# A change to a kernel

A Trainium2 kernel in raw Bass. Each change is traced through the code before it is run; then its result is given, and at the end why.

## The inputs

From the reference program:

~~~python
D_MODEL = 1024
BATCH = 1
SEQ = 512
DEPTH = 2
PLE_DIM = 256
N_EVEN = (DEPTH + 1) // 2
N_ODD = DEPTH // 2
DA_HEADS = 4
DA_HEAD_DIM = 64
DA_V_DIM = 2 * DA_HEAD_DIM
DA_QK_WIDTH = DA_HEADS * 2 * DA_HEAD_DIM
DA_WIDTH = DA_HEADS * DA_V_DIM
HG_HEADS = 4
HG_KDIM = 128
HG_VDIM = 128
HG_KWIDTH = HG_HEADS * HG_KDIM
HG_WIDTH = HG_HEADS * HG_VDIM
HG_CHUNK = 64
DL_HEADS = 16
DL_HEAD_DIM = D_MODEL // DL_HEADS
DL_PAIRS = ((128, 1), (512, 4), (2048, 16))
FFN_DIM = 4 * D_MODEL
ROPE_THETA = 500000.0
ROT_DIM = 64 // 4
ALPHA = (2 * DEPTH) ** 0.25
BETA = (8 * DEPTH) ** -0.25
LN_EPS = 1e-5
Q_BLOCK = 128
DEPTH_2 = 1
GRID_W = 64
N_MEM = 256
EPS = 1e-6
ATT_HEADS = 8
ATT_KV_HEADS = 2
ATT_HEAD_DIM = 64
ATT_WIDTH = ATT_HEADS * ATT_HEAD_DIM
KV_WIDTH = ATT_KV_HEADS * ATT_HEAD_DIM
ROPE_THETA_2 = 10000.0
SGU_GROUPS = 4
SGU_WIDTH = 512
SGU_GROUP_CH = SGU_WIDTH // SGU_GROUPS
SGU_CHUNK = 128
IN_COLS = ATT_WIDTH + 2 * KV_WIDTH + 2 * SGU_WIDTH + 2 * D_MODEL
TOP_K = 2
def setup_inputs(seed=0):
    out = dict(first_inputs(seed))
    for name, value in second_inputs(seed + 1).items():
        if name != "x":
            out[name + "_2"] = value
    return out
def setup_inputs(seed=0):
    import zlib
    import numpy as np
    out = dict(_drawn_inputs(seed))
    spreads = {}
    factors = {'da_lambda': 7.727,
     'da_subln_g': 7.756,
     'hg_lb_logits': 8.0,
     'hg_norm_g': 7.515,
     'ple_norm_g': 3.038,
     'g_q_2': 8.0,
     'g_k_2': 5.934,
     'sgu_ln_b_2': 5.336,
     'g_cross_2': 3.749,
     'g_mem_2': 2.675,
     'b_rg_2': 35.388,
     'b_re_2': 39.403}
    for name, (base, spread) in spreads.items():
        noise = np.random.default_rng([zlib.crc32(name.encode()), seed]).standard_normal(out[name].shape)
        drawn = base * np.exp(spread * noise) if base else spread * noise
        out[name] = __import__('jax').numpy.asarray(drawn.astype(out[name].dtype))
    for name, factor in factors.items():
        out[name] = (out[name] * factor).astype(out[name].dtype)
    return out
~~~

## The kernel

This version passes the check below. Parts that the changes do not touch are left out, as marked.

~~~python
import numpy as np
import concourse.bass as bass
from concourse import mybir
from contextlib import ExitStack
F32 = mybir.dt.float32
F32R = mybir.dt.float32r
U32 = mybir.dt.uint32
ACT = mybir.ActivationFunctionType
ALU = mybir.AluOpType
AX = mybir.AxisListType
P = 128
S = 512
NT = S // P
D = 1024
# ... lines 15 to 22 left out
HALF = 512
SLOTS = 4
PIECE = 1024
LOOK = 3
HG_CHUNK = 64
NEG = -1e30
C_IDENT = 0
C_CAUSAL = C_IDENT + P
# ... lines 31 to 36 left out
C_ALL = C_SIN2 + NT * 32
SLOT_TILES = 2 * S // P + N_EXPERTS - 1
ALL_TILES = 24
# ... lines 40 to 56 left out
def shape_constants():
    c = np.zeros((P, C_ALL), np.float32)
    p = np.arange(P)
    c[:, C_IDENT:C_IDENT + P] = np.eye(P)
    dist = (3 - np.arange(S)[None, :] // P) * P + p[:, None] - np.arange(S)[None, :] % P
    c[:, C_CAUSAL:C_CAUSAL + S] = np.where(dist >= 0, 0.0, NEG)
# ... lines 63 to 75 left out
        c[:, at:at + NT * n] = table.reshape(NT, P, n).transpose(1, 0, 2).reshape(P, NT * n)
    return c
class Group:
    def __init__(self, name, srcs, form, lhs, chunk0=0, kc=2, width=HALF, banks=4, toks=S, ready=None):
# ... lines 80 to 85 stand in the diff
        self.groups, self.n_pieces, self.n_banks, self.done, self.freed = [], 0, 0, [], []
    def place(self, body, trips=1):
        dn, db = sum(len(g.srcs) for g in body), sum(g.banks for g in body)
        first = True
# ... lines 90 to 103 left out
    def seal(self):
        count = {}
        for g in self.groups:
            count[g.release] = count.get(g.release, 0) + g.banks
# ... lines 108 to 118 left out
class Steps:
    def __init__(self, eng, sem):
        self.eng, self.sem, self.n, self.i, self.stride = eng, sem, 0, None, 0
    def mark(self, ins):
        self.n += 1
        ins.then_inc(self.sem, 1)
        return self.n
    def wait(self, n=None):
        self.eng.wait_ge(self.sem, at(self.n if n is None else n, self.stride, self.i))
    def do(self, ins):
        self.mark(ins)
        self.wait()
# ... lines 131 to 135 left out
def bass_two_blocks(nc, t, consts, route_consts, tokens, slot_y, out):
    ctx = ExitStack()
    with ctx:
# ... lines 139 to 141 left out
        def sem(name):
            if name not in sems:
                sems[name] = ctx.enter_context(nc.semaphore(name.replace(".", "_")))
            return sems[name]
# ... lines 146 to 151 left out
        X = sb("X", [P, NT, D])
        cst = sb("cst", [P, C_ALL])
# ... lines 154 to 183 left out
        bank = [ctx.enter_context(nc.psum_tensor(f"bank{b}", [P, HALF], F32)) for b in range(8)]
# ... lines 185 to 191 left out
        ident = cst[:, C_IDENT:C_IDENT + P]
# ... lines 193 to 214 left out
        mv = stat[:, 48:56].rearrange("p (t a) -> p t a", t=NT)
        sd = stat[:, 64:96]
        rs = stat[:, 96:128]
# ... lines 218 to 225 left out
        m0_hg = plan.place([
# ... lines 227 to 229 left out
        HID = 8
        NQ = FFN // (HID * P)
# ... lines 232 to 251 left out
        tail0 = tail_groups(0, t["ev_w_out"][0], 0)
        m1_qk = plan.place([tok(f"qk{c}", w_in1, c * HALF) for c in range(4)])
        m1_v = plan.place([tok(f"v{c}", w_in1, 2 * D + c * HALF) for c in range(2)])
        tail1 = tail_groups(1, t["od_w_out"][0], NQ * HID)
        m2_su, m2_sv = plan.place([tok("su", w_in2, 768), tok("sv", w_in2, 1280)])
# ... lines 257 to 261 left out
        m2_out = plan.place([tok(f"wo{c}", t["w_out_2"][0], c * HALF) for c in range(2)])
# ... lines 263 to 288 left out
        def used(n, i, dn, trips=2):
# ... lines 290 to 293 left out
            name2, after = plan.done[n + 2 * dn]
            assert name == name1 == name2 and after - nxt == nxt - base > 0
            return sem(name), at(base, nxt - base, i)
        def freed(k, dg, i):
# ... lines 298 to 301 left out
            name2, after = plan.freed[k + 2 * dg]
# ... lines 303 to 311 left out
        DMID, DEND, EB, QD, KD, KE = (area(12288 + 512 * k, S) for k in range(6))
        KET, AM, QA, QB = (area(12288 + 512 * k, S) for k in range(6, 10))
        STATE = area(4096, 8, P)
# ... lines 315 to 329 left out
        GA, GB = area(0, NT, D), area(4096, NT, D)
# ... lines 331 to 339 left out
        tr = Count()
        for name, k in (("x", 8), ("mix0", 8), ("ln1_0", 8), ("p0", 2), ("ln2_0", 8), ("x1", 8),
                        ("ln1_1", 8), ("p1", 2), ("ln2_1", 8), ("m2", 8), ("sgu", 4), ("merged", 8),
                        ("cross", 8), ("mem", 8), ("moe", 8)):
            tr.add(name, k)
        src = Count()
        for name in ("mix0", "ln1_0", "ln2_0", "x1", "ln1_1", "ln2_1", "x2", "m2", "sgu", "merged",
# ... lines 347 to 359 left out
        def toks_of(tile):
            return slice(tile * P, (tile + 1) * P)
        def rows_of(half):
            return slice(half * 64, half * 64 + 64)
        def strip(start, tile):
            lo = (NT - 1 - tile) * P
            return cst[:, start + lo:start + S]
        diff_units = [unit(d_qt[rows_of(c), h, toks_of(i)], d_kt[rows_of(c), h, 0:(i + 1) * P], (i + 1) * P,
                           strip(C_CAUSAL, i), [d_v[:, k, h * P:(h + 1) * P] for k in range(i + 1)], (h, i, c))
                      for h in range(4) for i in range(NT) for c in range(2)]
        dilated_units = [unit(l_qt[rows_of(c), hp, toks_of(i)], l_kt[rows_of(c), hp, 0:(i + 1) * P], (i + 1) * P,
# ... lines 371 to 374 left out
        gqa_units = [unit(g_qt[rows_of(c), hp, toks_of(i)], g_kt[rows_of(c), hp // 2, :], S, None,
# ... lines 376 to 378 left out
        cross_units = [unit(c_qt[:, h, toks_of(i)], c_kt[:, h, :], N_MEM, None,
                            [c_vt[:, k, h * P:(h + 1) * P] for k in range(2)], c_ot[:, h % 2, i, :])
                       for h in range(4) for i in range(NT)]
        tr_chunks = {"p0": 2, "p1": 2, "sgu": 4}
# ... lines 383 to 388 stand in the diff
            return v.rearrange("(o n) -> o n", o=1).partition_broadcast(P) if len(v.shape) == 1 else v
        slots_y = slot_y.rearrange("(t p) d -> t p d", p=P)
        def of_tile(step, base, t_, i):
            return at(step * t_ + base, 2 * step, i)
# ... lines 393 to 395 left out
        def _(sp):
            def load(g, i=None):
                for j, piece in enumerate(g.srcs):
# ... lines 399 to 401 left out
                    dst = w_raw[:, n % SLOTS, :].rearrange("p (c n) -> p c n", c=g.kc)
                    sp.dma_start(dst, piece(i)).then_inc(w_loaded[n % SLOTS], 16)
            for g in (*m0_hg, m0_q, m0_k, m0_v):
# ... lines 405 to 414 left out
            tail(tail0)
            for g in (*m1_qk, *m1_v):
                load(g)
            tail(tail1)
            for g in (m2_su, m2_sv, m2_q, m2_kv, *m2_gates, *m2_att, *m2_sgu, *m2_out, c_q, c_k, c_v, *c_o):
                load(g)
            for i in range(NT):
                sp.wait_ge(sem("src_ready"), src.start["moe"] + i + 1)
# ... lines 423 to 427 left out
            def load_pieces(g, expert, i=None):
                for j, piece in enumerate(g.srcs):
# ... lines 430 to 432 left out
                    dst = w_raw[:, n % SLOTS, :].rearrange("p (c n) -> p c n", c=2)
                    sp.dma_start(dst, src_ap).then_inc(w_loaded[n % SLOTS], 16)
# ... lines 435 to 454 left out
            for i in range(NT):
                sp.wait_ge(sem("src_ready"), src.start["final"] + i + 1)
                sp.dma_start(out_v[i], X[:, i, :]).then_inc(sem("stored"), 16)
            sp.wait_ge(sem("stored"), 16 * NT)
        @block.gpsimd
        def _(pool):
            def load(dst, src_ap, name, **kw):
                pool.dma_start(dst, src_ap, **kw).then_inc(sem(name), 16)
# ... lines 463 to 475 left out
            def tail(layer, free_sem, free_at):
# ... lines 477 to 481 left out
                pool.wait_ge(sem("src_ready"), src.start[f"ln1_{layer}"] + NT)
                load(GAIN[0], row(t["ln2_g"][layer]), "gain_a")
                load(GAIN[1], row(t["ln2_b"][layer]), "gain_a")
            tail(0, "src_ready", src.start["mix0"] + NT)
            tail(1, "ot_lo", ot.start["gqa"])
            pool.wait_ge(sem("src_ready"), src.start["x2"] + NT)
# ... lines 488 to 490 left out
            pool.wait_ge(sem("src_ready"), src.start["m2"] + NT)
# ... lines 492 to 513 left out
            for i in range(NT):
                for k in range(2):
                    pool.indirect_dma_start(back[:, i, k, :], None, slot_y,
                                            bass.IndirectOffsetOnAxis(slot_of[:, k, i:i + 1], 0))\
                        .then_inc(sem(f"back{i}"), 16)
# ... lines 519 to 528 stand in the diff
                    return
                act.wait_ge(w_loaded[n % SLOTS], at(16 * (n // SLOTS + 1), 16 * dn // SLOTS, i))
                if n >= SLOTS:
                    act.wait_ge(*used(n - SLOTS, i, dn))
                nc.scalar.copy(w_h[:, n % SLOTS, :], w_raw[:, n % SLOTS, :]).then_inc(sem("w_hi"), 1)
            def split_for(g, i=None):
                for j in range(len(g.srcs)):
                    if i is not None or g.n + LOOK + j < first_expert_piece or g.n >= first_expert_piece:
                        split(g.n + LOOK + j, i, g.dn)
# ... lines 538 to 544 stand in the diff
                    nc.scalar.activation(dst[:, c, :], bank[qt_bank[name] + c][:, :], ACT.Copy, scale=scale)\
                        .then_inc(sem("qt_copied"), 1)
            def attention(name, units, probs, pt, ot_dst=None):
                u0, n = un.start[name], len(units)
                per = n // ot_chunks.get(name, 1)
                def exps(k):
# ... lines 551 to 560 left out
                    nc.scalar.activation(probs[:, k % 2, 0:w["keys"]], src_ap, ACT.Exp, scale=scale,
                                         bias=neg_max[:, k % 4:k % 4 + 1],
                                         accum_out=row_sum[:, k % 4:k % 4 + 1]).then_inc(sem("at_prob"), 1)
                def copy_pt(k):
# ... lines 565 to 568 left out
                    nc.scalar.copy(pt[:, k % 2, 0:w["keys"]], bank[2 + k % 2][:, 0:w["keys"]])\
                        .then_inc(sem("at_ptcopy"), 1)
                def out_chunk(hp):
                    act.wait_ge(sem("ot_done"), ot.start[name] + hp + 1)
                    nc.scalar.copy(ot_dst[0][:, hp, :], bank[6 + hp % 2][:, :]).then_inc(sem("ot_hi"), 1)
# ... lines 574 to 580 left out
            def root(name, dst, src_ap, scale, bias):
                act.wait_ge(sem(name + ".stat"), 1)
                nc.scalar.activation(dst, src_ap, ACT.Sqrt, bias=bias, scale=scale).then_inc(sem(name + ".root"), 1)
            def square_sums(name, src_v, tiles, waits, junk=JUNK):
                for i in range(tiles):
                    for s_, v_ in waits(i):
                        act.wait_ge(s_, v_)
                    if i:
                        own.wait()
                    own.mark(nc.scalar.activation(junk, src_v[:, i, :], ACT.Square, accum_out=ms[:, i:i + 1]))
                own.wait()
# ... lines 592 to 594 left out
            def tail(layer, groups):
# ... lines 596 to 601 left out
                nc.scalar.activation(sd[:, 0:NT], mv[:, :, 1], ACT.Sqrt, bias=eps1).then_inc(sem(f"ln1_{layer}.root"), 1)
                for i in range(NT):
                    act.wait_ge(sem("src_ready"), src.start[f"ln1_{layer}"] + i + 1)
                    nc.scalar.activation(Y[:, i, :], X[:, i, :], ACT.Copy, scale=ALPHA).then_inc(sem(f"y_{layer}"), 1)
                transposed(f"ln1_{layer}", XT)
                hid0 = layer * NQ * HID
                with act.Fori(0, NQ) as i:
                    own.enter(i, 2 * 2 * 4)
                    for g in ffn:
# ... lines 611 to 613 left out
                        for m in range(4):
# ... lines 615 to 621 left out
                            nc.scalar.copy(ht_h[:, h, :], slot).then_inc(sem("hid_hi"), 1)
# ... lines 623 to 627 left out
                nc.scalar.activation(sd[:, 4:4 + NT], mv[:, :, 1], ACT.Sqrt, bias=eps1).then_inc(sem(f"ln2_{layer}.root"), 1)
# ... lines 629 to 673 left out
            for k, g in enumerate(seq):
                split_for(g)
                if 1 <= k <= 4:
                    dst = l_qt if k <= 2 else l_kt
# ... lines 678 to 681 left out
            square_sums("m2", X, NT, lambda i: [(sem("src_ready"), src.start["x2"] + i + 1)])
# ... lines 683 to 697 left out
            nc.scalar.copy(ws_t.rearrange("p g q -> p (g q)"), bank[7][:, :]).then_inc(sem("ws_t"), 1)
            transposed("sgu", HT)
            attention("gqa", gqa_units, g_p, g_pt, HT)
            for k, g in enumerate(m2_gates):
                split_for(g)
                dst = GA if k < 2 else GB
# ... lines 704 to 712 left out
            square_sums("cross", X, NT, lambda i: [(sem("bank_free"), plan.freed[m2_out[1].g][1] - 3 + i)])
            transposed("cross", XT)
            act.wait_ge(sem("src_ready"), src.start["cross"] + NT)
# ... lines 716 to 727 left out
            square_sums("moe", X, NT, lambda i: [(sem("bank_free"), plan.freed[c_o[1].g][1] - 3 + i)],
# ... lines 729 to 731 left out
            nc.scalar.copy(rt_h[:, :, :], rt_raw[:, :, :]).then_inc(sem("rt_hi"), 1)
            act.wait_ge(sem("rt_mm"), 1)
            nc.scalar.copy(gated[0:20, :], bank[7][0:20, :]).then_inc(sem("rt_rows"), 1)
# ... lines 735 to 755 left out
            def store(t_, i=None):
                act.wait_ge(sem("m_out"), of_tile(2, 2, t_, i))
                dst = slots_y[t_] if i is None else slots_y[bass.ds(2 * i + t_, 1)].rearrange("o p d -> (o p) d")
                act.dma_start(dst, slot_out[:, t_ % 2, :]).then_inc(moved("y_stored", t_, i)[0], 16)
# ... lines 760 to 792 left out
            for i in range(NT):
                act.wait_ge(sem("final_x"), i + 1)
                if i:
                    own.wait()
                own.do(nc.scalar.activation(w_raw[:, 0, :], X[:, i, :], ACT.Square, accum_out=ms[:, i:i + 1]))
                nc.scalar.activation(sd[:, i:i + 1], ms[:, i:i + 1], ACT.Sqrt, bias=eps2, scale=1.0 / D)\
                    .then_inc(sem("final_root"), 1)
        @block.vector
        def _(dve):
            own = Steps(dve, sem("dve_step"))
            V = nc.vector
            def tell(sem_, n=1):
                own.wait()
                dve.sem_inc(sem_, n)
            def split(n, i, dn):
# ... lines 808 to 810 left out
                s_ = n % SLOTS
                V.tensor_tensor(w_l[:, s_, :], w_raw[:, s_, :], w_h[:, s_, :].bitcast(F32), ALU.subtract)\
# ... lines 813 to 816 left out
                        split(g.n + LOOK + j, i, g.dn)
            def full(g, k, i=None):
                dve.wait_ge(sem("bank_full"), at(g.b + k + 1, g.db, i))
                return bank[4 * (g.g % 2) + k]
            def transposed(name, dst, toks=S):
# ... lines 822 to 828 stand in the diff
                    V.tensor_copy(dst[:, i, cols], full(g, i)[:, 0:g.width]).then_inc(sem("bank_free"), 1)
            def layer_norm_stats(name, src_v, halves):
                for i in range(NT):
                    for a in range(halves):
                        own.mark(V.bn_stats(bn[:, i, a, :], src_v[:, i, a * HALF:(a + 1) * HALF]))
                own.wait()
                for i in range(NT):
                    own.mark(V.bn_aggr(mv[:, i, :], bn[:, i, 0:halves, :].rearrange("p a s -> p (a s)")))
                own.wait()
                tell(sem(name + ".stat"))
            def layer_norm_apply(name, src_v, dst, gain, bias, sd_ap):
# ... lines 840 to 854 stand in the diff
                for i in range(tiles):
                    V.scalar_tensor_tensor(dst[:, i, :], src_v[:, i, :], rs[:, 8 + i:9 + i], gain,
                                           ALU.mult, ALU.mult).then_inc(sem(signal), 1)
            def head_norm(name, v, sq, gain, factor, other, heads, width):
                own.do(V.tensor_tensor(sq, v, v, ALU.mult))
                own.do(V.tensor_reduce(ms[:, 0:heads], sq, AX.X, ALU.add))
                tell(sem(name + ".stat"))
                dve.wait_ge(sem(name + ".root"), 1)
                own.do(V.reciprocal(rs[:, 0:heads], sd[:, 0:heads]))
                own.do(V.tensor_tensor(v, v, rs[:, 0:heads].unsqueeze(2).to_broadcast([P, heads, width]), ALU.mult))
                own.do(V.scalar_tensor_tensor(v, v, factor, gain.unsqueeze(1).to_broadcast([P, heads, width]),
# ... lines 866 to 868 left out
            def rotate(x1, x2, c, s, shape, temps, out1, out2, name):
                c, s = c.to_broadcast(shape), s.to_broadcast(shape)
                for tmp, a, b in zip(temps, (x1, x2, x1, x2), (c, s, s, c)):
                    own.mark(V.tensor_tensor(tmp, a, b, ALU.mult))
                own.wait()
                for (o1, o2) in zip(out1, out2):
                    own.mark(V.tensor_tensor(o1, temps[0], temps[1], ALU.subtract))
                    own.mark(V.tensor_tensor(o2, temps[2], temps[3], ALU.add))
                own.wait()
            def rope_heads(g, stage, tmp0, last):
# ... lines 879 to 883 left out
                x1, x2 = v[:, :, :, 0:8], v[:, :, :, 8:16]
                temps = [area(tmp0 + 256 * k, NT, 8, 8) for k in range(4)]
                rotate(x1, x2, cos1.unsqueeze(2), sin1.unsqueeze(2), [P, NT, 8, 8], temps, [x1], [x2], None)
                tell(sem("roped"))
            def attention(name, units, probs, finish, ot_src=None, ot_dst=None):
                u0, n = un.start[name], len(units)
                per = n // ot_chunks.get(name, 1)
                def row_max(k):
# ... lines 892 to 894 left out
                    if w["mask"] is None:
                        V.tensor_reduce(nm, bank[k % 2][:, 0:w["keys"]], AX.X, ALU.max, negate=True)\
# ... lines 897 to 910 left out
                for k in range(n + OT_LAG + 1):
# ... lines 912 to 915 left out
                    if ot_dst is not None and k >= OT_LAG and (k - OT_LAG) % per == per - 1:
                        hp = (k - OT_LAG) // per
                        dve.wait_ge(sem("ot_hi"), ot.start[name] + hp + 1)
                        V.tensor_tensor(ot_dst[1][:, hp, :], bank[6 + hp % 2][:, :],
                                        ot_dst[0][:, hp, :].bitcast(F32), ALU.subtract).then_inc(sem("ot_lo"), 1)
# ... lines 921 to 931 left out
            def tail(layer, groups):
# ... lines 933 to 948 left out
                with dve.Fori(0, NQ) as i:
                    for k, g in enumerate(ffn):
                        split_for(g, i)
                        if k < 2:
                            for m in range(4):
                                h = 4 * k + m
                                dve.wait_ge(sem("hid_hi"), at(hid0 + h + 1, HID, i))
                                V.tensor_tensor(ht_l[:, h, :], TMP[:, m, :], ht_h[:, h, :].bitcast(F32),
                                                ALU.subtract).then_inc(sem("hid_lo"), 1)
# ... lines 958 to 969 left out
                layer_norm_apply(f"ln2_{layer}", Y, X, GAIN[0], GAIN[1], sd[:, 4:4 + NT])
# ... lines 971 to 975 left out
                for k, g in enumerate(gate):
# ... lines 977 to 979 left out
                    for i in range(NT):
# ... lines 981 to 985 left out
                        V.tensor_tensor(X[:, i, cols], X[:, i, cols], TMP[:, i, :], ALU.add)\
                            .then_inc(sem(f"gate_{layer}.used" if k == 0 else "src_ready"), 1)
            own.mark(V.memset(eps1, EPS1))
            own.mark(V.memset(eps2, EPS2))
            for k in range(4):
                own.mark(V.memset(small[:, 700 + k:701 + k], float(4 - k)))
            own.wait()
# ... lines 993 to 995 left out
                own.do(V.tensor_tensor_reduce(out=area(12288, 64), in0=lam_in[:, 2 * a, :], in1=lam_in[:, 2 * a + 1, :],
                                              scale=1.0, scalar=0.0, op0=ALU.mult, op1=ALU.add,
                                              accum_out=small[:, 740 + a:741 + a]))
            V.tensor_tensor(small[:, 744:748], lb_in[:, 0, :], lb_in[:, 1, :], ALU.subtract).then_inc(sem("lb_in"), 1)
# ... lines 1000 to 1005 stand in the diff
            dve.wait_ge(sem("lb"), 1)
            own.mark(V.tensor_scalar(one_lb, lb, -1.0, 1.0, ALU.mult, ALU.add))
            own.do(V.tensor_tensor(nlam, lam_t[:, 1:2], lam_t[:, 0:1], ALU.subtract))
            own.do(V.tensor_scalar(nlam, nlam, -0.2, None, ALU.add))
# ... lines 1010 to 1015 left out
            for h in range(4):
                dve.wait_ge(sem("hg.sq"), h + 1)
                own.mark(V.tensor_tensor(HQ[:, h, :], HQ[:, h, :], SGQ[:, h, :], ALU.mult))
            for i in range(NT):
                dve.wait_ge(sem("hg.sg"), i + 1)
                own.mark(V.tensor_tensor(HG[:, i, :], HG[:, i, :], SGG[:, i, :], ALU.mult))
            dve.wait_ge(sem("reset"), 2)
            for h in range(4):
                dve.wait_ge(sem("hg.ln"), h + 1)
                own.mark(V.tensor_tensor_scan(SGF[:, h, :], RESET, LF[:, h, :], 0.0, ALU.mult, ALU.add))
            own.wait()
            for m in (AM, QA, QB):
                own.mark(V.memset(m, 0.0))
            chunks = [P, S // HG_CHUNK, HG_CHUNK]
# ... lines 1030 to 1033 left out
            for h in range(4):
                b = by_chunk(SGF[:, h, :])
                own.mark(V.tensor_tensor(by_chunk(DMID), b, b[:, :, 31:32].to_broadcast(chunks), ALU.subtract))
                V.tensor_tensor(by_chunk(DEND), b[:, :, 63:64].to_broadcast(chunks), b, ALU.subtract)\
                    .then_inc(sem("hg.d"), 1)
                own.wait()
                dve.wait_ge(sem("hg.e"), 4 * h + 4)
                own.mark(V.tensor_tensor(QD, QD, HQ[:, h, :], ALU.mult))
                V.tensor_tensor(KD, KD, HF[:, h, :], ALU.mult).then_inc(sem("hg.qk"), 1)
                V.tensor_tensor(KE, KE, HF[:, h, :], ALU.mult).then_inc(sem("hg.ke"), 1)
                own.mark(V.tensor_tensor(by_pair(QA, 0), by_pair(HQ[:, h, :], 0), by_pair(EB, 0), ALU.mult))
                own.mark(V.tensor_tensor(by_pair(QB, 1), by_pair(HQ[:, h, :], 1), by_pair(EB, 1), ALU.mult))
                dve.wait_ge(sem("hg.a"), h + 1)
                pair = cst[:, C_PAIR:C_PAIR + P].bitcast(U32).unsqueeze(1).to_broadcast([P, NT, P])
                own.mark(V.copy_predicated(AM.rearrange("p (t s) -> p t s", s=P), pair,
# ... lines 1049 to 1061 left out
            own.wait()
# ... lines 1063 to 1075 left out
            tell(sem("src_ready"), NT)
# ... lines 1077 to 1086 left out
            dve.wait_ge(sem("gain_a"), gain_a["m2"])
# ... lines 1088 to 1098 left out
            own.wait()
# ... lines 1100 to 1121 left out
            own.wait()
# ... lines 1123 to 1132 left out
            for i in range(NT):
                dve.wait_ge(sem("sgu_mm"), i + 1)
                for g in range(4):
                    cols = slice(g * P, (g + 1) * P)
                    ins = V.scalar_tensor_tensor(SU[:, i, cols], bank[i][:, cols], b_s[:, g:g + 1], SU[:, i, cols],
                                                 ALU.add, ALU.mult)
                ins.then_inc(sem("src_ready"), 1)
# ... lines 1140 to 1150 left out
            for k, g in enumerate(m2_sgu):
# ... lines 1152 to 1157 left out
                for i in range(NT):
                    ins = V.tensor_tensor(GA[:, i, cols], GA[:, i, cols], GB[:, i, cols], ALU.add)
                    if k:
                        ins.then_inc(sem("src_ready"), 1)
# ... lines 1162 to 1185 left out
            V.tensor_tensor(rt_l[:, :, :], rt_raw[:, :, :], rt_h[:, :, :].bitcast(F32), ALU.subtract).then_inc(sem("rt_lo"), 1)
# ... lines 1187 to 1195 left out
            def best(v, m, shifted, key, one_hot, signal=None):
                own.do(V.tensor_reduce(m, v, AX.X, ALU.max))
                ins = V.tensor_tensor(shifted, v, m.unsqueeze(2).to_broadcast(wide), ALU.subtract)
# ... lines 1199 to 1217 left out
            V.tensor_tensor(rt(32, NT), rt(152, NT), rt(148, NT), ALU.subtract).then_inc(sem("rt.e"), 1)
# ... lines 1219 to 1230 left out
            own.wait()
# ... lines 1232 to 1258 left out
            own.wait()
# ... lines 1260 to 1285 left out
            def slots_lo(t_, half, i=None):
                chunks = slice(4 * half, 4 * half + 4)
                dve.wait_ge(sem("m_xhi"), of_tile(2, half + 1, t_, i))
                V.tensor_tensor(xs_l[:, t_ % 2, chunks, :], bank[5 + half][:, :].rearrange("p (c s) -> p c s", c=4),
                                xs_h[:, t_ % 2, chunks, :].bitcast(F32), ALU.subtract).then_inc(sem("m_xlo"), 1)
# ... lines 1291 to 1319 left out
            def normalised(i):
                dve.wait_ge(sem("final_root"), i + 1)
                own.do(V.reciprocal(rs[:, i:i + 1], sd[:, i:i + 1]))
                V.scalar_tensor_tensor(X[:, i, :], X[:, i, :], rs[:, i:i + 1], FINAL_GAIN, ALU.mult, ALU.mult)\
                    .then_inc(sem("src_ready"), 1)
            for i in range(NT):
                dve.wait_ge(sem(f"back{i}"), 32)
                own.do(V.scalar_tensor_tensor(X[:, i, :], back[:, i, 0, :], share[:, 0, i:i + 1], X[:, i, :],
                                              ALU.mult, ALU.add))
                V.scalar_tensor_tensor(X[:, i, :], back[:, i, 1, :], share[:, 1, i:i + 1], X[:, i, :],
# ... lines 1330 to 1334 left out
        def _(pe):
            T = nc.tensor
            def product(g, i=None):
# ... lines 1338 to 1341 left out
                last_piece = len(g.srcs) - 1
                for j in range(len(g.srcs)):
                    n = g.n + j
                    pe.wait_ge(sem("w_lo"), at(n + 1, g.dn, i))
# ... lines 1346 to 1351 stand in the diff
                                name, base, step = g.ready[c]
                                pe.wait_ge(sem(name), at(base, step, i))
                            for p, (a, b) in enumerate(((hi_op, wh), (hi_op, wl), (lo_op, wh))):
                                first, last = j == kk == p == 0, j == last_piece and kk == g.kc - 1 and p == 2
                                if g.form == "tok":
                                    mm = T.matmul(bank[set0 + m][:, 0:g.width], a[:, c, toks_of(m)], b[:, kk, :],
                                                  start=first, stop=last)
                                else:
                                    mm = T.matmul(bank[set0 + m][:, 0:g.toks], b[:, kk, m * P:(m + 1) * P],
                                                  a[:, c, 0:g.toks], start=first, stop=last)
                        if j == last_piece:
                            mm.then_inc(sem("bank_full"), 1)
                    if j < last_piece:
                        mm.then_inc(sem("piece_used"), 1)
            def all_free(g):
# ... lines 1367 to 1380 stand in the diff
                return lambda i, c: v[:, i, c * P:(c + 1) * P]
            roped = [0]
            def query_chunks(name, stage, k, waits=()):
                roped[0] += 1
                pe.wait_ge(sem("roped"), roped[0])
                for c in range(k):
                    for i in range(NT):
                        mm = T.transpose(bank[qt_bank[name] + c][:, toks_of(i)], stage(i, c), ident)
                    mm.then_inc(sem("qt_done"), 1)
            def copied(name, k):
                pe.wait_ge(sem("qt_copied"), qt.start[name] + k)
            def attention(name, units, probs, pt, ot_src=None):
                u0, n = un.start[name], len(units)
                per = n // ot_chunks.get(name, 1)
                def scores(k):
# ... lines 1396 to 1398 left out
                    T.matmul(bank[k % 2][:, 0:w["keys"]], w["q"], w["k"], start=True, stop=True)\
                        .then_inc(sem("at_scores"), 1)
                def trans(k):
# ... lines 1402 to 1405 left out
                    for c in range(w["keys"] // P):
                        mm = T.transpose(bank[2 + k % 2][:, toks_of(c)], probs[:, k % 2, toks_of(c)], ident)
                    mm.then_inc(sem("at_trans"), 1)
                def values(k):
# ... lines 1410 to 1414 left out
                    for c, v in enumerate(w["v"]):
                        mm = T.matmul(bank[4 + k % 2][:, 0:v.shape[-1]], pt[:, k % 2, toks_of(c)], v,
                                      start=c == 0, stop=c == m - 1)
                    mm.then_inc(sem("at_values"), 1)
                for k in range(n + OT_LAG + 1):
# ... lines 1420 to 1425 left out
                    if ot_src is not None and k >= OT_LAG and (k - OT_LAG) % per == per - 1:
# ... lines 1427 to 1430 left out
                        for i in range(NT):
                            mm = T.transpose(bank[6 + hp % 2][:, toks_of(i)], ot_src[:, hp % 2, i, :], ident)
                        mm.then_inc(sem("ot_done"), 1)
# ... lines 1434 to 1436 left out
            def tail(layer, groups):
# ... lines 1438 to 1441 left out
                transpose(f"ln1_{layer}", tiles_of(X), waits=src_waits(f"ln1_{layer}"))
# ... lines 1443 to 1446 left out
                transpose(f"p{layer}", tiles_of(PTOK), waits=[[(sem("p_in"), 16 * (layer + 1))]] * NT)
                for g in proj:
                    product(g)
                all_free(proj[1].g)
                transpose(f"ln2_{layer}", tiles_of(X), waits=src_waits(f"ln2_{layer}"))
# ... lines 1452 to 1459 stand in the diff
            for h in range(4):
                hv = slice(h * P, (h + 1) * P)
                pe.wait_ge(sem("hg.qk"), h + 1)
                for i in range(NT):
                    mm = T.matmul(bank[0][:, toks_of(i)], KD[:, toks_of(i)], QD[:, toks_of(i)], start=True, stop=True)
                mm.then_inc(sem("hg.a"), 1)
                pe.wait_ge(sem("hg.ke"), h + 1)
                for i in range(NT):
                    mm = T.transpose(bank[1][:, toks_of(i)], KE[:, toks_of(i)], ident)
                mm.then_inc(sem("hg.kt"), 1)
                pe.wait_ge(sem("hg.ket"), h + 1)
                for c in range(7):
                    rows = slice(64 * (c % 2), 64 * (c % 2) + 64)
                    mm = T.matmul(bank[2 + c % 2][:, toks_of(c // 2)], KET[rows, toks_of(c // 2)],
                                  HI[rows, c // 2, hv], start=True, stop=True)
                mm.then_inc(sem("hg.ds"), 1)
                pe.wait_ge(sem("hg.state"), h + 1)
                for i in range(NT):
                    o = bank[4][:, toks_of(i)]
                    T.matmul(o, AM[:, toks_of(i)], HI[:, i, hv], start=True, stop=False)
                    if i:
                        T.matmul(o, QA[:, toks_of(i)], STATE[:, 2 * i, :], start=False, stop=False)
                    mm = T.matmul(o, QB[:, toks_of(i)], STATE[:, 2 * i + 1, :], start=False, stop=True)
                mm.then_inc(sem("hg.o"), 1)
# ... lines 1484 to 1486 left out
            query_chunks("q0", tiles_of(d_stage), 4)
            copied("q0", 4)
            product(m0_v)
            query_chunks("k0", tiles_of(d_stage), 4)
# ... lines 1491 to 1493 left out
            transpose("mix0", lambda i, c: (d_o if c < 4 else HI)[:, i, (c % 4) * P:(c % 4 + 1) * P],
                      waits=src_waits("mix0"))
            tail(0, tail0)
            transpose("x1", tiles_of(X), waits=src_waits("x1"))
            seq = (*m1_qk, *m1_v)
            for k, g in enumerate(seq):
                product(g)
                if 1 <= k <= 4:
                    query_chunks(f"qk{k - 1}", tiles_of(l_stage), 4)
# ... lines 1503 to 1506 left out
            transpose("m2", tiles_of(XN), waits=src_waits("m2"))
# ... lines 1508 to 1515 left out
            for g in range(4):
                mm = T.transpose(bank[7][:, toks_of(g)], ws_in[:, g, :], ident)
            mm.then_inc(sem("ws_done"), 1)
            pe.wait_ge(sem("ws_t"), 1)
            pe.wait_ge(sem("sgu.vn"), 1)
            for i in range(NT):
                for g in range(4):
                    mm = T.matmul(bank[i][:, toks_of(g)], ws_t[:, g, :], SV[:, i, toks_of(g)], start=True, stop=True)
                mm.then_inc(sem("sgu_mm"), 1)
            for s_, v_ in src_waits("sgu")[-1]:
                pe.wait_ge(s_, v_)
            transpose("sgu", tiles_of(SU), waits=src_waits("sgu"))
# ... lines 1528 to 1531 left out
            transpose("merged", tiles_of(GA), waits=src_waits("merged"))
# ... lines 1533 to 1535 left out
            transpose("cross", tiles_of(XN), waits=src_waits("cross"))
            transpose("mem", tiles_of(MEM), tiles=2, waits=src_waits("mem", 2))
# ... lines 1538 to 1545 left out
            transpose("moe", tiles_of(xn), waits=src_waits("moe"))
            pe.wait_ge(sem("rt_lo"), 1)
            for c in range(8):
                for p, (a, b) in enumerate(((xt_h, rt_h), (xt_h, rt_l), (xt_l, rt_h))):
                    mm = T.matmul(bank[7][0:20, :], b[:, c, :], a[:, c, :], start=c == p == 0, stop=c == 7 and p == 2)
            mm.then_inc(sem("rt_mm"), 1)
            pe.wait_ge(sem("rt_rows"), 1)
            for i in range(NT):
                mm = T.transpose(bank[6][:, i * 20:(i + 1) * 20], gated[0:20, toks_of(i)], ident[0:20, 0:20])
            mm.then_inc(sem("rt_cols"), 1)
# ... lines 1556 to 1563 left out
            for j in range(2 * NT):
                mm = T.matmul(bank[7][:, 128:128 + ALL_TILES], in_place[:, j, :], in_tile[:, j, :],
                              start=j == 0, stop=j == 2 * NT - 1)
            mm.then_inc(sem("numbered"), 1)
            def slots_transposed(t_, i=None):
                pe.wait_ge(*moved("slot_in", t_, i))
                for half in range(2):
                    if t_:
                        pe.wait_ge(sem("m_xlo"), of_tile(2, half - 1, t_, i))
                    for c in range(4):
                        at_c = slice((4 * half + c) * P, (4 * half + c + 1) * P)
                        mm = T.transpose(bank[5 + half][:, toks_of(c)], slot_in[:, t_ % 2, at_c], ident)
                    mm.then_inc(sem("m_xtrans"), 1)
            def hidden_transposed(t_, i=None):
                pe.wait_ge(sem("m_val"), of_tile(1, 1, t_, i))
                for c in range(4):
                    mm = T.transpose(bank[2][:, toks_of(c)], value_[:, toks_of(c)], ident)
                mm.then_inc(sem("m_trans"), 1)
            def slot_product(g, operand, i, js=None):
                last_piece = len(g.srcs) - 1
                for j in js or range(len(g.srcs)):
# ... lines 1585 to 1588 left out
                    for kk in range(2):
                        hi, lo = operand(2 * j + kk)
                        for p, (a, b) in enumerate(((hi, wh), (hi, wl), (lo, wh))):
                            mm = T.matmul(bank[g.bank][:, :], a, b[:, kk, :], start=j == kk == p == 0,
                                          stop=j == last_piece and kk == 1 and p == 2)
                    mm.then_inc(sem("bank_full" if j == last_piece else "piece_used"), 1)
# ... lines 1595 to 1635 left out
def kernel(**inputs):
# ... lines 1637 to 1649 left out
    consts = nc.dram_tensor("shape_constants_dram", c.shape, F32, kind="ExternalInput").ap()
# ... lines 1651 to 1659 left out
~~~

## The check

Each version is built for the chip and then run in the instruction-level simulator with its race detector on. The run must end, and the outputs must be finite and agree with the reference within bounds. A version can fail by a data race, a semaphore race, a deadlock, NaN or inf, wrong values, a read of memory that it has not written, or a refusal by the build. The simulator fills memory that was never written with NaN and refuses most reads of bytes that still belong to an earlier tile.

## Change 1, to the kernel above

~~~diff
--- before.py
+++ after.py
@@ -80,6 +80,7 @@
         self.name, self.srcs, self.form, self.lhs = name, srcs, form, lhs
         self.chunk0, self.kc, self.width, self.banks, self.toks = chunk0, kc, width, banks, toks
         self.ready = ready or {}
+        self.after = None
         self.release = "bank_free"
 class Plan:
     def __init__(self):
@@ -383,6 +384,13 @@
         c0_of = {"sgu": 4}
         qt_bank = {name: 4 * (g.g % 2) for name, g in (("q0", m0_q), ("k0", m0_k), *(
             (f"qk{k}", g) for k, g in enumerate(m1_qk)), ("q2", m2_q), ("kv2", m2_kv))}
+        follows = {"x": m0_hg[0], "mix0": tail0[0][0], "ln1_0": tail0[1][0], "p0": tail0[2][0], "ln2_0": tail0[3][0],
+                   "x1": m1_qk[0], "ln1_1": tail1[1][0], "p1": tail1[2][0], "ln2_1": tail1[3][0], "m2": m2_su,
+                   "merged": m2_out[0]}
+        def tr_bank(name, c):
+            return bank[(4 * (follows[name].g % 2) + c) % 8] if name in follows else bank[c]
+        for name, g in follows.items():
+            g.after = name
         ot_chunks = {"dilated": 8, "gqa": 4, "cross": 4}
         OT_LAG = 3
         def row(v):
@@ -519,10 +527,11 @@
         gain_a = {"ln1_0": 32, "ln2_0": 64, "ln1_1": 96, "ln2_1": 128, "m2": 144, "moe": 160}
         @block.scalar
         def _(act):
-            act.dma_start(cst[:, :], consts).then_inc(sem("const_in"), 16)
+            act.dma_start(ident, consts[:, C_IDENT:C_IDENT + P]).then_inc(sem("ident_in"), 16)
             x_v = t["x"][0].rearrange("(t p) d -> t p d", p=P)
             for i in range(NT):
-                act.dma_start(X[:, i, :], x_v[i]).then_inc(sem("x_in"), 16)
+                act.dma_start(X[:, i, :], x_v[i]).then_inc(sem(f"x_in{i}"), 16)
+            act.dma_start(cst[:, C_CAUSAL:C_ALL], consts[:, C_CAUSAL:C_ALL]).then_inc(sem("const_in"), 16)
             own = Steps(act, sem("act_step"))
             def split(n, i, dn):
                 if n >= plan.n_pieces:
@@ -538,7 +547,8 @@
             def transposed(name, dst, toks=S):
                 for c in range(tr_chunks.get(name, 8)):
                     act.wait_ge(sem("tr_done"), tr.start[name] + c + 1)
-                    nc.scalar.copy(dst[0][:, c0_of.get(name, 0) + c, 0:toks], bank[c][:, 0:toks]).then_inc(sem("tr_hi"), 1)
+                    nc.scalar.copy(dst[0][:, c0_of.get(name, 0) + c, 0:toks], tr_bank(name, c)[:, 0:toks])\
+                        .then_inc(sem("tr_hi"), 1)
             def queries(name, dst, k, scale=1.0):
                 for c in range(k):
                     act.wait_ge(sem("qt_done"), qt.start[name] + c + 1)
@@ -822,7 +832,7 @@
                 for c in range(tr_chunks.get(name, 8)):
                     k = c0_of.get(name, 0) + c
                     dve.wait_ge(sem("tr_hi"), tr.start[name] + c + 1)
-                    V.tensor_tensor(dst[1][:, k, 0:toks], bank[c][:, 0:toks], dst[0][:, k, 0:toks].bitcast(F32),
+                    V.tensor_tensor(dst[1][:, k, 0:toks], tr_bank(name, c)[:, 0:toks], dst[0][:, k, 0:toks].bitcast(F32),
                                     ALU.subtract).then_inc(sem("tr_lo"), 1)
             def evacuate(g, dst, cols=slice(0, HALF)):
                 for i in range(g.banks):
@@ -840,15 +850,10 @@
                 dve.wait_ge(sem(name + ".root"), 1)
                 own.do(V.reciprocal(rs[:, 0:NT], sd_ap))
                 for i in range(NT):
-                    own.mark(V.tensor_scalar(dst[:, i, :], src_v[:, i, :], mv[:, i, 0:1], rs[:, i:i + 1],
-                                             ALU.subtract, ALU.mult))
-                own.wait()
-                for i in range(NT):
-                    own.mark(V.tensor_tensor(dst[:, i, :], dst[:, i, :], gain, ALU.mult))
-                n0 = own.n - NT
-                for i in range(NT):
-                    own.wait(n0 + i + 1)
-                    V.tensor_tensor(dst[:, i, :], dst[:, i, :], bias, ALU.add).then_inc(sem("src_ready"), 1)
+                    own.do(V.scalar_tensor_tensor(dst[:, i, :], src_v[:, i, :], mv[:, i, 0:1], gain,
+                                                  ALU.subtract, ALU.mult))
+                    V.scalar_tensor_tensor(dst[:, i, :], dst[:, i, :], rs[:, i:i + 1], bias,
+                                           ALU.mult, ALU.add).then_inc(sem("src_ready"), 1)
             def rms_apply(name, src_v, dst, gain, tiles, signal):
                 dve.wait_ge(sem(name + ".root"), 1)
                 own.do(V.reciprocal(rs[:, 8:8 + tiles], sd[:, 0:tiles]))
@@ -1000,6 +1005,7 @@
             for n in range(LOOK):
                 split(n, None, 0)
             transposed("x", XT)
+            dve.wait_ge(sem("const_in"), 16)
             for g, dst in zip(m0_hg, (HQ, HF, HI, HG)):
                 split_for(g)
                 evacuate(g, dst)
@@ -1346,6 +1352,10 @@
                     wh = w_h[:, n % SLOTS, :].rearrange("p (c n) -> p c n", c=g.kc)
                     wl = w_l[:, n % SLOTS, :].rearrange("p (c n) -> p c n", c=g.kc)
                     for m in range(g.banks):
+                        if g.after and (j == 0 or m == 0):
+                            chunks = tr_chunks.get(g.after, 8)
+                            need = min(chunks, max(g.kc * (j + 1), m + 1 if j == 0 else 0))
+                            pe.wait_ge(sem("tr_lo"), tr.start[g.after] + need)
                         for kk in range(g.kc):
                             c = g.chunk0 + g.kc * j + kk
                             if m == 0 and c in g.ready:
@@ -1367,14 +1377,16 @@
                 for k in (g - 1, g):
                     pe.wait_ge(sem(plan.freed[k][0]), plan.freed[k][1])
             def transpose(name, src_tile, tiles=NT, waits=()):
-                for c in range(tr_chunks.get(name, 8)):
-                    for i in range(tiles):
-                        if c == 0:
-                            for s_, v_ in waits[i]:
-                                pe.wait_ge(s_, v_)
-                        mm = T.transpose(bank[c][:, toks_of(i)], src_tile(i, c), ident)
-                    mm.then_inc(sem("tr_done"), 1)
-                pe.wait_ge(sem("tr_lo"), tr.start[name] + tr_chunks.get(name, 8))
+                chunks = tr_chunks.get(name, 8)
+                for i in range(tiles):
+                    for s_, v_ in waits[i]:
+                        pe.wait_ge(s_, v_)
+                    for c in range(chunks):
+                        mm = T.transpose(tr_bank(name, c)[:, toks_of(i)], src_tile(i, c), ident)
+                        if i == tiles - 1:
+                            mm.then_inc(sem("tr_done"), 1)
+                if name not in follows:
+                    pe.wait_ge(sem("tr_lo"), tr.start[name] + chunks)
             def src_waits(name, tiles=NT):
                 return [[(sem("src_ready"), src.start[name] + i + 1)] for i in range(tiles)]
             def tiles_of(v):
@@ -1452,8 +1464,8 @@
                 for g in gate:
                     product(g)
                 all_free(gate[1].g)
-            pe.wait_ge(sem("const_in"), 16)
-            transpose("x", tiles_of(X), waits=[[(sem("x_in"), 64)]] * NT)
+            pe.wait_ge(sem("ident_in"), 16)
+            transpose("x", tiles_of(X), waits=[[(sem(f"x_in{i}"), 16)] for i in range(NT)])
             for g in m0_hg:
                 product(g)
             all_free(m0_hg[3].g)
~~~

### Trace

1. The hunks in order, without judgement.
   - `Group` gains `self.after = None`.
   - `follows` maps eleven transposes to the group that consumes each. `tr_bank(name, c)` gives `bank[(4 * (g.g % 2) + c) % 8]`, or `bank[c]` for sgu, cross, mem and moe.
   - ACT loads `ident` with `ident_in`, the four X tiles with `x_in0..3`, and the other columns of `cst` with `const_in`.
   - The ACT and DVE versions of `transposed` read `tr_bank`.
   - `layer_norm_apply` becomes two `scalar_tensor_tensor` instructions per tile, using mv, rs, gain and bias.
   - DVE waits `const_in` after `transposed("x", XT)`.
   - `product` waits on `tr_lo` piecewise for `g.after`.
   - `transpose` loops tiles outside and chunks inside, and waits for all `tr_lo` only if the name is not in `follows`.
   - The PE start waits `ident_in` and `x_in{i}`.

2. Constant loads. `C_CAUSAL = C_IDENT + P`, so columns 0..127 and 128..C_ALL-1 cover `cst` once, without overlap. PE reads `ident` after `ident_in >= 16`. Each X tile has its own semaphore, so a value of 16 means that DMA has landed. This also avoids the hazard of a shared DMA count that the Trainium skill's DMA page describes. The printed readers of the other columns (causal strips, `pair`, cos and sin) are on DVE, behind `dve.wait_ge(sem("const_in"), 16)`. The printed DVE code before that wait (memsets, lambda, `lb_in`, splits, `transposed("x")`) reads no constant column. Any ACT or Pool reader in left-out lines is not visible.

3. Does anything read X before all four tiles are in? PE increments `tr_done` only at `i == tiles - 1`, after waiting `x_in0` to `x_in3`. ACT and DVE follow through `tr_done` and `tr_hi`, so they inherit all four loads.

4. Transposes of x by hand. `m0_hg[0]` is group 0, so its set starts at bank 0 and chunks 0..7 go to banks 0..7. Tile 0 writes columns 0..127 of all eight banks, and tile 3 writes columns 384..511 and increments eight times, for c = 0..7. PE matmuls complete in order, so `tr_done = start + c + 1` means chunk c is complete in all four column blocks. Each transpose is a complete write with nothing to accumulate, so clearing the bank's written-bits between tiles loses no data.

5. For an odd group, chunks 0..3 go to banks 4..7 and chunks 4..7 to banks 0..3. PE, ACT and DVE all use the same function, so they agree. ACT on chunk c+1 and DVE on chunk c are in different banks.

6. Product over a bank still being copied. In the first piece (j = 0, kc = 2), m = 0 needs 2, m = 1 needs 2, m = 2 needs 3 and m = 3 needs 4. Bank set0+m holds chunk m, and `tr_lo >= start + m + 1` means DVE has read it; DVE waited for `tr_hi`, so ACT has too. Piece 1 at m = 0 needs 4, piece 2 needs 6 and piece 3 needs 8. Operand chunks 2j and 2j+1 are therefore written in both halves before use. The waits at m = 0 cover the later m.

7. Does the next group, in the other set, meet chunks 4..7? It is issued after the last piece of the following group, where need = 8 for a 1024-deep product. PE has therefore already waited for DVE's reads of all eight banks. For p0 and p1 there are two chunks: need = min(2, 2) = 2, and banks set0+2 and set0+3 were not touched by the transpose.

8. Loops. `tail0[1][0]` runs inside `Fori(0, NQ)`. Its added wait has a constant target. `tr_lo` is printed only as a DVE increment that rises, so the wait is met on trip 0 and passes at once in the middle and last trips. The unpacking order of `tail_groups` is left out. The printed order is ln1, p, `proj`, ln2, `gate`, with indices 1, 2 and 3 following the output groups at 0, which fits.

9. Bank freedom under the new tile order. Before, banks 1..7 were written only after all NT source waits; now tile 0's wait admits writes to every bank. Which transposes relied on the later waits?
   - sgu is the sharp case. DVE reads `bank[i]` for SU tile i and then increments `src_ready`, while the transpose writes banks 0..3 at tile 0. With only `start + 1`, PE would overwrite banks 1..3. The lines `for s_, v_ in src_waits("sgu")[-1]: pe.wait_ge(s_, v_)` stand before the call, so all four tiles are finished first.
   - x1 increments per tile, but `all_free(gate[1].g)` ends the tail before it.
   - ln2 follows `all_free(proj[1].g)`.
   - cross and moe increment only after a root that needs all four square sums, which waited on the `bank_free` of every tile.
   - mem follows the full `tr_lo` wait of cross.
   - For mix0, ln1, p, m2 and merged, the lines before the call are partly left out. A printed `tell(sem("src_ready"), NT)` raises four at once, and layer-norm stats need every tile before ln1's apply. Nothing printed shows an unfreed bank.

10. Dropping the final `tr_lo` wait. Could a source be overwritten early? ACT and DVE each go through `transposed` before their later writes, and `tr_done` follows the final source read. Could XT be overwritten while an older product reads it? `tr_done` is attached to a PE matmul later in order than those products, so they have completed.

11. A cycle? A product waits on `tr_lo`, which needs `tr_hi` and `tr_done`. Both `transposed` loops contain no split and no wait on a product. The PE transposes stand before the product. The first three pieces are split ahead (LOOK = 3). No wait leads back.

12. Layer norm. The first instruction gives (x - mean) * gain and the second gives that * rs + bias, which is algebraically the old result. `own.do` waits for the first before the second reads `dst`, and `rs` was also written through `own.do`. Operands are fp32 SBUF tensors with [P,1] fp32 scalars, which is legal for VectorE. A single-source 2-port mode does not arise, and input and output coincide exactly in the in-place form.

13. Signals now come while later tiles are unfinished. ACT writes `Y[:, i, :]` only after `start + i + 1`, and both instructions of tile i are then done. After ln1, Pool reloads `GAIN[0]` and `GAIN[1]` only at `start + NT`. By then every first instruction was waited for and every second has signalled, so no gain or bias read is pending. The old gain read had no wait of its own between the root and the multiply either, so the load wait must stand before the call, in left-out lines; the new read is also after the root.

14. Weighing. Rounding in the norms changes only in the last bits. A few semaphores are added; the total cannot be formed. The riskiest new access is the tile-outer transpose writing every bank on the first tile. In the sgu case it is closed by the printed `src_waits("sgu")[-1]` wait, and the piecewise product is closed by `need`. No fault is found; the remaining risk lies in left-out lines. The version is expected to pass.

Verdict before the run: it passes the check (chance of passing: 86 in 100).

### Result

The version passed the check.

## Why change 1 passed

A near version failed with a data race:

~~~text
RaceCondition: Single-core race (core 0)
READ(cst) without proper synchronization with prior op WRITE(cst) that updates const_in to 16, but this READ only waited on const_in >= 0. The prior op is SDMA packets on HWDGE queue of Activation (qActDynamicHW) engines 0,1,2,3,4,5,6,7,8,9,10,11,12,13,14,15 (#5 on engine 0).
Prior Instruction I-1411 : ACT DMACopy out=[dt.float32@cst_set+128:[[1600, 128], [1, 1472]]] in=[dt.float32@shape_constants_dram_set+128:[[1600, 128], [1, 1472]]] queue=qActDynamicHW mode=Copy oob_is_err=True cce_op=AluOpType.bypass single_packet=False ant_dge_precooked=True  update:S[const_in]+=16
[cut]
~~~

From that version to this one:

~~~diff
--- before.py
+++ after.py
@@ -1006,4 +1006,5 @@
                 split(n, None, 0)
             transposed("x", XT)
+            dve.wait_ge(sem("const_in"), 16)
             for g, dst in zip(m0_hg, (HQ, HF, HI, HG)):
                 split_for(g)
~~~

The easiest place to break is the split of the constant load. The baseline filled all of `cst` with one DMA, and PE ran `pe.wait_ge(sem("const_in"), 16)` before the first transpose. DVE inherited that through `tr_done` and `tr_hi`, so every later DVE read of `cst` was ordered.

The change makes PE wait only for `ident_in`, which covers the columns of `ident`. The remaining columns arrive by a separate DMA that raises `const_in`, so the chain through PE no longer covers them. The line that restores the order is `dve.wait_ge(sem("const_in"), 16)`, placed after `transposed("x", XT)` and before the evacuations.

The near version differs by that line alone. Its message names the write `cst_set+128`, `[1, 1472]` per partition, that is columns 128 to 1599, and a READ that "only waited on const_in >= 0". The cut message does not name the reader. It is likely a DVE use of those columns, such as `pair` or a causal strip, since the added wait is on DVE.

The deciding rule is in the message: a read must be synchronized with the DMA that wrote the bytes, here through its increment of `const_in`. The Trainium skill's DMA page agrees: the data has landed only at the full 16, and the writes of two DMAs on one queue are not ordered, so `ident_in` says nothing about the later load.

The trace in hindsight. The forecast was right. Step 2 decided it: it split `cst` at column 128, separated `ident_in` from `const_in`, and placed the printed DVE readers behind the new wait. It did not say that the removed PE wait had carried this order before. Step 2 left ACT and Pool readers open, step 8 the order in `tail_groups`, step 9 several bank frees and step 13 the gain-load wait, all in left-out lines. The pass shows no race there in the simulator; a run on a chip is not run.

To carry over. When one DMA is split in two with separate semaphores, list each engine that reads the second part and check that its own waits, or a chain from another engine, still reach that part's semaphore.
